# A change to a kernel

A Trainium2 kernel in raw Bass. Each change is traced through the code before it is run; then its result is given, and at the end why.

## The inputs

From the reference program:

~~~python
D_MODEL = 1024
BATCH = 1
SEQ = 128
DEPTH = 2
DEC_BATCH = 1
DEC_SEQ = 512
PAST_LEN = 128
GRID_W = 64
Q_BLOCK = 128
ROPE_THETA = 10000.0
DIFF_HEADS = 4
DIFF_HEAD_DIM = 64
DIFF_V_DIM = 2 * DIFF_HEAD_DIM
DIFF_QK_WIDTH = DIFF_HEADS * 2 * DIFF_HEAD_DIM
DIFF_WIDTH = DIFF_HEADS * DIFF_V_DIM
GQA_HEADS = 8
GQA_KV_HEADS = 2
GQA_HEAD_DIM = 64
GQA_GROUP = GQA_HEADS // GQA_KV_HEADS
GQA_WIDTH = GQA_HEADS * GQA_HEAD_DIM
GQA_KV_WIDTH = GQA_KV_HEADS * GQA_HEAD_DIM
FOURIER_GROUPS = 4
FOURIER_GROUP_DIM = 128
FOURIER_WIDTH = FOURIER_GROUPS * FOURIER_GROUP_DIM
N_BRANCH = 3
BRANCH_WIDTH = 512
IN_SIZES = (DIFF_QK_WIDTH, DIFF_QK_WIDTH, DIFF_WIDTH, GQA_WIDTH, GQA_KV_WIDTH, GQA_KV_WIDTH,
            FOURIER_WIDTH, N_BRANCH * D_MODEL)
IN_COLS = sum(IN_SIZES)
PEER_HEADS = 8
PEER_KEYS = 128
PEER_EXPERTS = PEER_KEYS * PEER_KEYS
PEER_QUERY_DIM = 128
PEER_HALF = PEER_QUERY_DIM // 2
PEER_TOPK = 16
PEER_CHUNK = 128
DEEPNORM_ALPHA = (2 * DEPTH) ** 0.25
def setup_inputs(seed: int = 0) -> dict:
    key = jax.random.key(seed)
    ks = jax.random.split(key, 24)
    def nrm(k, shape, scale):
        return jax.random.normal(k, shape, jnp.float32) * scale
    d = D_MODEL
    return {
        'x_prompt': nrm(ks[0], (BATCH, SEQ, d), 1.0),
        'x_sample': nrm(ks[1], (DEC_BATCH, DEC_SEQ, d), 1.0),
        'cache_diff_k': nrm(ks[2], (DEC_BATCH, DEPTH, PAST_LEN, DIFF_HEADS, 2 * DIFF_HEAD_DIM), 1.0),
        'cache_diff_v': nrm(ks[3], (DEC_BATCH, DEPTH, PAST_LEN, DIFF_HEADS, DIFF_V_DIM), 1.0),
        'cache_gqa_k': nrm(ks[4], (DEC_BATCH, DEPTH, PAST_LEN, GQA_KV_HEADS, GQA_HEAD_DIM), 1.0),
        'cache_gqa_v': nrm(ks[5], (DEC_BATCH, DEPTH, PAST_LEN, GQA_KV_HEADS, GQA_HEAD_DIM), 1.0),
        'c': nrm(ks[6], (DEC_BATCH, d), 1.0),
        'c_ctx': nrm(ks[7], (d,), 1.0),
        'w_mod': nrm(ks[8], (DEPTH, d, 6 * d), 0.5 * d ** -0.5),
        'b_mod': nrm(ks[9], (DEPTH, 6 * d), 0.01),
        'w_in': nrm(ks[10], (DEPTH, d, IN_COLS), d ** -0.5),
        'diff_lam': nrm(ks[11], (DEPTH, 4, DIFF_HEAD_DIM), 0.1),
        'diff_norm_g': 1.0 + nrm(ks[12], (DEPTH, DIFF_V_DIM), 0.01),
        'q_norm_g': 1.0 + nrm(ks[13], (DEPTH, GQA_HEAD_DIM), 0.01),
        'k_norm_g': 1.0 + nrm(ks[14], (DEPTH, GQA_HEAD_DIM), 0.01),
        'w_branch': nrm(ks[15], (DEPTH, N_BRANCH, BRANCH_WIDTH, d), DEEPNORM_BETA * BRANCH_WIDTH ** -0.5),
        'w_out': nrm(ks[16], (DEPTH, d, d), DEEPNORM_BETA * d ** -0.5),
        'ln_g': 1.0 + nrm(ks[17], (DEPTH, 2, d), 0.01),
        'ln_b': nrm(ks[18], (DEPTH, 2, d), 0.01),
        'peer_wq': nrm(ks[19], (DEPTH, d, PEER_HEADS * PEER_QUERY_DIM), d ** -0.5),
        'peer_subkeys': nrm(ks[20], (DEPTH, PEER_HEADS, 2, PEER_KEYS, PEER_HALF), PEER_HALF ** -0.5),
        'peer_u': nrm(ks[21], (DEPTH, PEER_EXPERTS, d), d ** -0.5),
        'peer_v': nrm(ks[22], (DEPTH, PEER_EXPERTS, d), DEEPNORM_BETA),
    }
def setup_inputs(seed=0):
    import zlib
    import numpy as np
    out = dict(_drawn_inputs(seed))
    spreads = {}
    factors = {'cache_diff_k': 7.599,
     'cache_diff_v': 7.265,
     'cache_gqa_k': 8.0,
     'cache_gqa_v': 8.0,
     'b_mod': 3.993,
     'diff_lam': 8.0,
     'diff_norm_g': 8.0,
     'q_norm_g': 8.0,
     'k_norm_g': 5.68}
    for name, (base, spread) in spreads.items():
        noise = np.random.default_rng([zlib.crc32(name.encode()), seed]).standard_normal(out[name].shape)
        drawn = base * np.exp(spread * noise) if base else spread * noise
        out[name] = __import__('jax').numpy.asarray(drawn.astype(out[name].dtype))
    for name, factor in factors.items():
        out[name] = (out[name] * factor).astype(out[name].dtype)
    return out
~~~

## The kernel

This version passes the check below. Parts that the changes do not touch are left out, as marked.

~~~python
from contextlib import ExitStack
from dataclasses import dataclass
import concourse.bass as bass
from concourse import mybir
from concourse.alu_op_type import AluOpType as ALU
F32 = mybir.dt.float32
F32R = mybir.dt.float32r
U32 = mybir.dt.uint32
BF16 = mybir.dt.bfloat16
ACT = mybir.ActivationFunctionType
AX = mybir.AxisListType
P = 128
D = 1024
KC = D // P
LAYERS = 2
NT = 5
T = NT * P
TILES = ((0, 1, 2), (3, 4))
# ... lines 19 to 119 left out
    pm: object
def group_of(t):
    return 0 if t in TILES[0] else 1
def out_step(group, k):
    return (0, 4 * len(TILES[0]))[group] + len(TILES[group]) * k
def layer_at(l, per_layer, n):
    return l * per_layer + n
def trunk(nc, weights, u_rows, v_rows, consts, match_in, x_in, cond, bcol, rows, lnrows, cache_k, cache_v, x_wait,
          y, new_dk, new_dv, new_gk, new_gv, gate_matrix, gate_splits, code_rows):
    ctx = ExitStack()
    with ctx:
        def sem(name):
            return ctx.enter_context(nc.semaphore(name))
        slab_floats = 53200
        slab_at = -(-nc.sbuf_base // 32) * 32
        ctx.enter_context(nc.sbuf_tensor("slab", [P, slab_floats], F32))
        def at(name, shape, offset, dt=F32):
            size = 1
            for s in shape:
                size *= s
            size = size // 2 if dt == BF16 else size
            assert offset + size <= slab_floats, (name, offset, size)
            t = nc.alloc_sbuf_tensor_at(name, [P] + list(shape), dt, offset=slab_at + 4 * offset)
            return t, offset + -(-size // 8) * 8
        o = 0
        const, o = at("const", [NCONST], o)
        row_at = o
        row, o = at("row", [512], o)
        sidx, _ = at("sidx", [NS, P], row_at, U32)
        sgate, _ = at("sgate", [NS, P], row_at + NS * P)
        bc, o = at("bc", [48], o)
        modc, o = at("modc", [48, 2], o)
        cnd, o = at("cnd", [KC, 2], o)
        cnds, o = at("cnds", [KC, 32], o)
        stats, o = at("stats", [NT, 2, 6], o)
        mv, o = at("mv", [NT, 2], o)
# ... lines 156 to 161 stand in the diff
        rinv, o = at("rinv", [4, 2], o)
        rneg, o = at("rneg", [2], o)
        steps_at = o
        steps, _ = at("steps", [TOPK, TOPK], steps_at, BF16)
        o = steps_at + TOPK * TOPK // 2
        masks, o = at("masks", [7], o, U32)
        ring_at = o
        ring, o = at("ring", [RING, SLOT], o)
        ht_at = o
        hT, o = at("hT", [KC, T], o)
        x_at = o
        x, o = at("x", [NT, D], o)
        gate2, o = at("gate2", [2, D], o)
        arena = o
        ring_lo, _ = at("ring_lo", [RING, SLOT], ring_at, F32R)
        hT_lo, _ = at("hT_lo", [KC, T], ht_at, F32R)
        h_hi = [at("h_hi_a", [KC, COLS[0]], x_at, F32R)[0], at("h_hi_b", [KC, COLS[1]], x_at + KC * COLS[0], F32R)[0]]
        def of_group(name, chunks, offset, dt=F32):
            a, t = at(name + "_a", [chunks, COLS[0]], offset, dt)
            b, t = at(name + "_b", [chunks, COLS[1]], t, dt)
            return [a, b], t
        def of_tile(pair, t):
            g = group_of(t)
            return pair[g][:, :, (t - FIRST[g]) * P:(t - FIRST[g]) * P + P]
        z_at = o
        z, o = at("z", [2, NT, 512], o)
        zk, o = at("zk", [NT, P], o)
        q_at = o
        qT, o = of_group("qT", 8, o)
        k_at = o
        kT, o = at("kT", [5, 768], o)
        V, o = at("V", [6, 640], o)
        f_at = o
        fT, o = of_group("fT", 4, o)
        ck_at = o
        ckb, _ = at("ckb", [640], ck_at)
# ... lines 198 to 200 left out
        xn, _ = at("xn", [NT, D], z_at)
# ... lines 202 to 326 left out
        ropes = const[:, C_ROPES:C_ROPES + P].rearrange("p (t f) -> p t f", t=4)
        PS = ctx.enter_context(nc.psum_tensor("PS", [P, 8 * 512], F32))
        def bank(b, a=0, e=512):
            return PS[:, b * 512 + a:b * 512 + e]
        def ln_bank(part, t, h):
            return 4 + (2 * t + h) % 4 if part == 0 else (6, 4, 2, 0, 2)[t] + h
        def query_at(j, size):
            if j < 4:
                return 6 + j // 2, 2 * size * (j % 2)
            return (2 + j % 2 if j < 8 else j % 4), 0
        def merge_banks(group, j):
            n = COLS[group]
            if group == 0:
                return bank(2 * (j % 2), 0, n), bank(2 * (j % 2) + 1, 0, n)
            b = j if j < 4 else j % 2
            return bank(b, 0, n), bank(b, n, 2 * n)
        slot_full = [sem(f"slot_full{i}") for i in range(RING + 1)]
        setup = sem("setup")
        ring_free = sem("ring_free")
        layer_free = sem("layer_free")
        bc_in = sem("bc_in")
        params = sem("params")
        ln1_rows = sem("ln1_rows")
        ln2_rows = sem("ln2_rows")
        kv_stored = sem("kv_stored")
        cond_clear = sem("cond_clear")
        cond_in = sem("cond_in")
        cond_ready = sem("cond_ready")
        mod_full = sem("mod_full")
        mrow_ready = sem("mrow_ready")
        col_full = sem("col_full")
        mod_ready = sem("mod_ready")
        modc_ready = sem("modc_ready")
        diag_ready = sem("diag_ready")
        row_full = sem("row_full")
        row_ready = sem("row_ready")
# ... lines 363 to 368 stand in the diff
        z_full = sem("z_full")
        z_ready = sem("z_ready")
        blk_ready = sem("blk_ready")
        tr_full = sem("tr_full")
        tr_ready = sem("tr_ready")
        f1_full = sem("f1_full")
        f1_ready = sem("f1_ready")
        f2_full = sem("f2_full")
        f2_ready = sem("f2_ready")
        f2_edges = sem("f2_edges")
        lam_sum = sem("lam_sum")
        lam_exp = sem("lam_exp")
        s_full = sem("s_full")
        tail_full = sem("tail_full")
        mx_ready = sem("mx_ready")
        p_ready = sem("p_ready")
        w_ready = sem("w_ready")
        t_full = sem("t_full")
        fifth_ready = sem("fifth_ready")
        pT_ready = sem("pT_ready")
        o_full = sem("o_full")
        o_ready = sem("o_ready")
        dn_ready = sem("dn_ready")
        br_full = sem("br_full")
        br_ready = sem("br_ready")
        x_away = sem("x_away")
        x_back = [sem(f"x_back{t}") for t in range(NT)]
        h_hi_ready = sem("h_hi_ready")
        h_lo_ready = sem("h_lo_ready")
        in_hi_ready = sem("in_hi_ready")
        in_lo_ready = sem("in_lo_ready")
        mhi_ready = sem("mhi_ready")
        mhi_full = [sem(f"mhi_full{i}") for i in range(2)]
        hi_stored = [sem(f"hi_stored{i}") for i in range(2)]
        lo_stored = [sem(f"lo_stored{i}") for i in range(2)]
        mlo_ready = sem("mlo_ready")
        olo_ready = sem("olo_ready")
        keys_full = sem("keys_full")
        mT_hi_ready = sem("mT_hi_ready")
        mT_lo_ready = sem("mT_lo_ready")
        mg_full = sem("mg_full")
        sg_ready = sem("sg_ready")
        mg_done = sem("mg_done")
        out_full = sem("out_full")
        out_done = sem("out_done")
        q_full = sem("q_full")
        q_ready = sem("q_ready")
        sc_full = sem("sc_full")
        score_ready = sem("score_ready")
        best_ready = sem("best_ready")
        sif_ready = sem("sif_ready")
        sif16_ready = sem("sif16_ready")
        exp_ready = sem("exp_ready")
        code_ready = sem("code_ready")
        code_away = sem("code_away")
        code_full = [sem(f"code_full{i}") for i in range(2)]
        match_full = sem("match_full")
        matched_a = sem("matched_a")
        matched_b = sem("matched_b")
        table_full = sem("table_full")
        quad_full = sem("quad_full")
        quad_ready = sem("quad_ready")
        g_stored = [sem(f"g_stored{i}") for i in range(2)]
        g_early = sem("g_early")
        g_front = sem("g_front")
# ... lines 434 to 583 left out
                load_g(1, 1)
                store_gates(NB // 2, NB, g_stored[1])
                sp.wait_ge(h_full, layer_at(l, 2 * NB, 2))
                load(l, PEER + RING)
                with sp.Fori(0, NB // 2 - 2) as i:
                    for u in range(4):
                        b2 = u // 2
                        if u % 2 == 0:
                            sp.wait_ge(h_full, l * (2 * NB) + i * 4 + 2 * (b2 + 2))
                        else:
                            sp.wait_ge(v_full, l * NB + i * 2 + (b2 + 1))
                        sp.dma_start(ring[:, (RING + 1 + u) % RING, :],
                                     weights[bass.ds(l * PER_LAYER + i * 4 + (PEER + RING + 1 + u), 1)]
                                     .rearrange("o p f -> (o p) f")
                                     ).then_inc(slot_full[(RING + 1 + u) % RING], 16)
                        if u % 2 == 0:
                            if u == 0:
                                sp.wait_ge(g_stored[1], layer_at(l, 16 * ND, 16 * ND))
                            sp.wait_ge(weighed, l * NB + i * 2 + (b2 + 1))
                            load_g(i * 2 + (2 + b2), b2)
                for s in range(2 * NB - 3, 2 * NB):
                    old = s - RING
                    if old % 2:
                        sp.wait_ge(h_full, layer_at(l, 2 * NB, 2 * ((old + 1) // 2 + 1)))
                    else:
                        sp.wait_ge(v_full, layer_at(l, NB, old // 2))
                    load(l, PEER + s)
                    if s < 2 * NB - 1:
                        b = s - (2 * NB - 3) + NB - 2
                        sp.wait_ge(weighed, layer_at(l, NB, b - 1))
                        load_g(b, b % 2)
            for t in range(NT):
                sp.wait_ge(layer_done, t + 1)
                sp.dma_start(y[t], x[:, t, :]).then_inc(y_stored, 16)
            sp.wait_ge(y_stored, 16 * NT)
        @block.gpsimd
        def _(pool):
            pool.dma_start(cnd[:, :, :], cond.rearrange("p (k s) -> p k s", s=2)).then_inc(cond_in, 16)
            for t in range(NT):
                pool.dma_start(x[:, t, :], x_in[t]).then_inc(x_away, 16)
            pool.dma_start(const[:, :], consts).then_inc(setup, 16)
            for l in range(LAYERS):
                def one(ap):
                    return ap[l:l + 1]
                pool.dma_start(bc[:, :], one(bcol).rearrange("o p n -> (o p) n")).then_inc(bc_in, 16)
                if l:
                    pool.wait_ge(got_used, N_GATHER * l)
                pool.dma_start(row[:, :], one(rows).rearrange("o n -> (o n)").partition_broadcast(P)).then_inc(params, 16)
                pool.dma_start(ckb[:, :], one(cache_k).rearrange("o p n -> (o p) n")).then_inc(params, 16)
                pool.dma_start(V[:, 5, :], one(cache_v).rearrange("o p n -> (o p) n")).then_inc(params, 16)
                for t in range(NT if l else 0):
                    pool.wait_ge(layer_free, NT * (l - 1) + t + 1)
                    pool.dma_start(x_wait[l, t], x[:, t, :]).then_inc(x_away, 16)
                for k in range(N_IN):
                    p = POSITION[IN_SLOT[k]]
                    pool.wait_ge(in_hi_ready, layer_at(l, N_IN, k + 1))
                    nc.gpsimd.tensor_tensor(ring_lo[:, p, :], ring[:, p, :], in_hi[k % 2][:, :].bitcast(F32),
                                            ALU.subtract).then_inc(in_lo_ready, 1)
                pool.wait_ge(blk_ready, layer_at(l, N_BLK, 2))
                pool.dma_start(one(new_gk).rearrange("o p n -> (o p) n"), zk[:, 0, :]).then_inc(kv_stored, 16)
                pool.wait_ge(z_ready, layer_at(l, N_Z, 5 * 9))
                pool.dma_start(one(new_dk).rearrange("o p n -> (o p) n"), z[:, 0, 0, :]).then_inc(kv_stored, 16)
                pool.dma_start(one(new_dv).rearrange("o p n -> (o p) n"), V[:, 0, 0:512]).then_inc(kv_stored, 16)
                pool.dma_start(one(new_gv).rearrange("o p n -> (o p) n"), V[:, 0, 512:640]).then_inc(kv_stored, 16)
                def slot_lo(g):
                    n = split_slot(0, g)
                    pool.wait_ge(mhi_ready, layer_at(l, N_MHI, g + 1))
                    nc.gpsimd.tensor_tensor(slot_lo_at(n), slot_at(n), mhi[g % 2][:, :].bitcast(F32),
                                            ALU.subtract).then_inc(mlo_ready, 1)
                for g in range(10):
                    slot_lo(g)
                pool.wait_ge(row_full, layer_at(l, 2, 2))
                pool.dma_start(lnr[:, :, :], lnrows[l * 2:l * 2 + 1].rearrange("o a n -> (o a n)")
                               .partition_broadcast(P)).then_inc(ln1_rows, 16)
                for g in range(10, 12):
                    slot_lo(g)
                for group in range(2):
                    pool.wait_ge(mg_full, layer_at(l, N_MG, 24 * group + 24))
                    for t in TILES[group]:
                        pool.dma_start(x_mix[:, t, :], x_wait[l, t] if l else x_in[t]).then_inc(x_back[t], 16)
                pool.wait_ge(out_full, layer_at(l, N_OUT, N_OUT))
                pool.dma_start(match[:, :, :].rearrange("p a k -> p (a k)").bitcast(F32), match_in).then_inc(table_full, 16)
                for t in range(NS + 1, NT):
                    pool.wait_ge(sif_ready, layer_at(l, NT, t + 1))
                    nc.gpsimd.tensor_copy(sif16[:, :, :, :], sif[:, :, :].unsqueeze(3).broadcast_to([P, 16, TOPK, TOPK])
                                          ).then_inc(sif16_ready, 1)
                pool.wait_ge(g_stored[0], layer_at(l, 16 * ND, 16 * ND))
                def gather(phase, k):
                    n = phase * P + k
                    if n == GB // 2:
                        pool.wait_ge(g_stored[1], layer_at(l, 16 * ND, 16 * ND - 16))
                        pool.wait_ge(g_early, 16 * (l + 1))
                        pool.wait_ge(g_front, 16 * (l + 1))
                    if n >= GB:
                        pool.wait_ge(got_used, layer_at(l, N_GATHER, n - GB + 1))
                    pool.indirect_dma_start(
                        out=got[n % GB], out_offset=None,
                        in_=u_rows[:, :] if phase % 2 == 0 else v_rows[:, :],
                        in_offset=bass.IndirectOffsetOnAxis(ap=sidx[:, phase // 2, k:k + 1], axis=0),
                    ).then_inc(got_full[n % GB], 16)
                for phase in range(PHASES):
                    if phase % 2 == 0:
                        pool.wait_ge(sidx_ready, layer_at(l, NS, phase // 2 + 1))
                    for k in range(P):
                        gather(phase, k)
                pool.wait_ge(v_full, layer_at(l, NB, NB))
                pool.dma_start(lnr2[:, :, :], lnrows[l * 2 + 1:l * 2 + 2].rearrange("o a n -> (o a n)")
                               .partition_broadcast(P)).then_inc(ln2_rows, 16)
            pool.wait_ge(kv_stored, 64 * LAYERS)
        @block.tensor
        def _(pe):
            mm = nc.tensor.matmul
            def group(out, pairs):
                for n, (a, b) in enumerate(pairs):
                    last = mm(out, a, b, start=(n == 0), stop=(n == len(pairs) - 1))
                return last
            def turn(out, in_):
                return nc.tensor.transpose(out, in_, ident)
            def mod_product(slot_w, out):
                w = slot_w.rearrange("p (k n) -> p k n", k=KC)
                for c in range(KC):
                    g = c % 4
# ... lines 706 to 712 stand in the diff
                    mm(out, a_hi, b_lo, start=False, stop=False)
                    return mm(out, a_lo, b_hi, start=False, stop=final)
                def modulation(slot, out):
                    wait_slot(pe, l, slot)
                    mod_product(slot_at(slot), out)
                def mod_columns(n, rows, b):
                    pe.wait_ge(mrow_ready, n)
                    for k in range(8):
                        last = turn(bank(b + k // 4, k % 4 * P, k % 4 * P + P), rows[:, k * P:k * P + P])
                    last.then_inc(col_full, 1)
                for k in range(FIRST_MODS):
# ... lines 724 to 729 stand in the diff
                    for t in tiles:
                        pe.wait_ge(xn_ready, layer_at(l, 10, 5 * part + t + 1))
                        for h in range(2):
                            j = 10 * part + 2 * t + h
                            if part == 0 and t >= 2:
                                if h == 0:
                                    pe.wait_ge(hT_ready, layer_at(l, N_HT, t - 1))
                                else:
                                    pe.wait_ge(hT_vector, layer_at(l, N_HTV, t - 1))
                            for c in range(4):
                                last = turn(bank(ln_bank(part, t, h), c * P, c * P + P),
                                            src[:, t - first, (4 * h + c) * P:(4 * h + c + 1) * P])
                            last.then_inc(xT_full, 1)
                ln_turn(0, xn, range(3))
                def modulations(k):
                    if k in COLUMNS_AFTER:
                        mod_columns(layer_at(l, N_COL, COLUMNS_AFTER[k] + 1), mrow, 6)
                    for n in range(16):
                        if IN_SLOT[k] < MOD2_SLOT[n] <= IN_SLOT[k] + MODS_AFTER[k]:
                            if n % 4 == 0 and n:
                                pe.wait_ge(modc_ready, layer_at(l, 4, n // 4))
                            modulation(MOD2_SLOT[n], bank(6 + n % 4 // 2, 256 * (n % 2), 256 * (n % 2) + 256))
                def project(k, turns=()):
                    pe.wait_ge(in_lo_ready, layer_at(l, N_IN, k + 1))
                    w_hi = in_hi[k % 2][:, :].rearrange("p (k n) -> p k n", k=KC)
                    w_lo = ring_lo[:, POSITION[IN_SLOT[k]], :].rearrange("p (k n) -> p k n", k=KC)
                    for t in range(NT):
                        j = 5 * k + t
                        if k == 0:
                            pe.wait_ge(h_lo_ready, layer_at(l, NT, t + 1))
                        if j >= 4:
                            pe.wait_ge(z_ready, layer_at(l, N_Z, j - 3))
                        for c in range(KC):
                            last = three(bank(j % 4, 0, 256), of_tile(h_hi, t)[:, c, :], hT_lo[:, c, t * P:t * P + P],
                                         w_hi[:, c, :], w_lo[:, c, :], c == 0, c == KC - 1)
                        last.then_inc(z_full, 1)
                        if k == 0 and t < 2:
                            ln_turn(0, xn, [t + 3])
# ... lines 768 to 953 left out
                def project_out(grp):
                    pe.wait_ge(mg_done, layer_at(l, N_MG, 24 * grp + 23))
                    tiles = TILES[grp]
# ... lines 957 to 1149 left out
        def _(act):
            A = nc.scalar.activation
            act.wait_ge(cond_in, 16)
            act.wait_ge(cond_clear, 1)
            A(cnds[:, :, 0:2], cnd[:, :, :], ACT.Silu).then_inc(cond_ready, 1)
            def mod_rows(slots, n, dst, src):
                act.wait_ge(mod_full, slots)
                if n is not None:
                    act.wait_ge(col_full, n)
                nc.scalar.copy(dst, src).then_inc(mrow_ready, 1)
            with act.Fori(0, LAYERS) as l:
                def root(k, n, n0=0):
                    act.wait_ge(var_ready, layer_at(l, N_STD, k + 1))
                    A(std[:, n0:n], var[:, n0:n], ACT.Sqrt).then_inc(std_ready, 1)
                def modulate(part, tiles):
                    for t in tiles:
                        s = 0 if t == 0 else 1
                        for h in range(1 if part == 0 else 2):
                            j = 10 * part + 2 * t + h
                            act.wait_ge(xT_full, layer_at(l, N_XT, j + 1))
                            b = ln_bank(part, t, h)
                            for c in range(4):
                                k = 4 * h + c
                                q = 24 * part + k
                                last = A(hT[:, k, t * P:t * P + P], bank(b, c * P, c * P + P), ACT.Identity,
                                         bias=modc[:, q, s:s + 1], scale=modc[:, q + 8, s:s + 1])
                            last.then_inc(hT_ready, 1)
                def in_slot_hi(k):
                    if k < N_IN:
                        wait_slot(act, l, IN_SLOT[k])
                        nc.scalar.copy(in_hi[k % 2][:, :], ring[:, POSITION[IN_SLOT[k]], :]).then_inc(in_hi_ready, 1)
                act.wait_ge(acc_taken, l + 1)
                for n in range(2):
                    mod_rows(layer_at(l, N_MOD, 4 * n + 4), None, mrow_first[n][:, :], PS[:, 1024 * n:1024 * n + 1024])
                root(0, NT)
                in_slot_hi(0)
                act.wait_ge(mod_ready, layer_at(l, 2, 1))
                for t in range(NT):
# ... lines 1188 to 1197 stand in the diff
                A(lamw[:, 2:4], lamw[:, 0:2], ACT.Exp).then_inc(lam_exp, 1)
                def project(k, turns=()):
                    for t in range(NT):
                        for args in turns[t] if turns else ():
                            qk_out(*args)
                        j = 5 * k + t
                        act.wait_ge(z_full, layer_at(l, N_Z, j + 1))
                        src = bank(j % 4, 0, 256)
                        if k < 2:
                            dst = z[:, 0, t, :].rearrange("p (c v d) -> p c v d", c=4, v=2)[:, :, k, :]
                            last = nc.scalar.copy(dst, src.rearrange("p (c d) -> p c d", c=4))
                        elif k == 2:
                            nc.scalar.copy(zk[:, t, :], src[:, 0:P])
                            last = nc.scalar.copy(V[:, t, 512:640], src[:, P:256])
                        else:
                            n = (k - 3) // 2
                            cols = slice(256 * ((k - 3) % 2), 256 * ((k - 3) % 2) + 256)
                            dst = [z[:, 1, t, cols], z[:, 0, t, cols], V[:, t, cols], z[:, 1, t, cols]][n]
                            last = nc.scalar.copy(dst, src)
                        last.then_inc(z_ready, 1)
                    in_slot_hi(k + 2)
                    for n, after in ((2, 1), (3, 4), (4, 7), (5, 9)):
                        if k == after:
                            mod_rows(layer_at(l, N_MOD, 4 * n + 4), layer_at(l, N_COL, n), mrow[:, :], PS[:, 3072:4096])
                tr = [0]
                def qk_out(dst, n, scale=1.0):
                    j = tr[0]
                    act.wait_ge(tr_full, layer_at(l, N_TR, j + 1))
                    src = bank(4 + j % 2, 0, n * P)
                    if dst.ndim == 3:
                        src = src.rearrange("p (c n) -> p c n", c=n)
                    if scale == 1.0:
                        nc.scalar.copy(dst, src).then_inc(tr_ready, 1)
                    else:
                        nc.scalar.mul(dst, src, scale).then_inc(tr_ready, 1)
                    tr[0] += 1
# ... lines 1234 to 1276 left out
                def exps(g):
# ... lines 1278 to 1281 left out
                    for m in range(2):
                        last = A(prob[:, g % 2, m, 0:w], PS[:, s0 + m * 640:s0 + m * 640 + w], ACT.Exp,
                                 bias=nbias[:, g % 2, m:m + 1], scale=-1.0, accum_out=rsum[:, g % 2, m:m + 1])
# ... lines 1285 to 1320 left out
                def sigmoids(group, j):
# ... lines 1322 to 1324 left out
                    A(sg[:, j % 2, 0:COLS[group]], merge_banks(group, j)[1], ACT.Sigmoid).then_inc(sg_ready, 1)
# ... lines 1326 to 1345 left out
                def exp_best(t, b):
                    act.wait_ge(best_ready, l * NT + t + 1)
                    A(b.pw[:, :, :], b.pv[:, :, :], ACT.Exp).then_inc(exp_ready, 1)
                slot_hi(0, 1)
                for j in range(24):
                    if j == 8:
                        for t in range(NT):
                            act.wait_ge(br_full, layer_at(l, N_BR, t + 1))
                            for g in range(2):
                                if t in TILES[g]:
# ... lines 1356 to 1366 left out
                for t in TILES[0]:
                    root(3 + t, t + 1, t)
                for t in TILES[0]:
# ... lines 1370 to 1417 left out
                def one_hot(t, n, side):
# ... lines 1419 to 1423 left out
                    A(h[:, side, :, :].rearrange("p k n -> p (k n)"), bank(4 + side), ACT.Relu
# ... lines 1425 to 1457 left out
                def gelu(b, buf_wait=True):
                    for j in range(2):
# ... lines 1460 to 1462 left out
                        A(act_g[:, j, :], bank(j, 0, TD), ACT.Gelu).then_inc(gelu_ready, 1)
# ... lines 1464 to 1468 left out
                def picked_gelu(s):
                    act.wait_ge(picked_ready, layer_at(l, NS, s + 1))
                    A(weight[:, :], picked[:, :], ACT.Gelu).then_inc(picked_act, 1)
                def block_of(i, u):
                    b = i * 2 + u
                    gelu(b)
                    split_hi((3 + 2 * u) % RING, i + (3 + 2 * u) // RING)
                    weight_hi(b, u)
                    split_hi((4 + 2 * u) % RING, i + (4 + 2 * u) // RING)
                act.wait_ge(g_stored[0], layer_at(l, 16 * ND, 16 * ND))
                split_hi(2, 0)
                gelu(0, False)
                split_hi(3, 0)
                weight_hi(0, 0)
                split_hi(0, 1)
                block_of(0, 1)
                for phase in range(PHASES):
                    first, final = phase * TURNS, phase * TURNS + TURNS
                    with act.Fori(max(first, 1), min(final, NB // 2 - 1)) as i:
                        for u in range(2):
                            block_of(i, u)
                    if phase % 2 == 0:
                        picked_gelu(phase // 2)
                gelu(NB - 2)
                split_hi(3, NB // 2 - 1)
                weight_hi(NB - 2, 0)
                gelu(NB - 1)
                weight_hi(NB - 1, 1)
                root(13, NT)
        @block.vector
        def _(dve):
            tt, ts_, copy = nc.vector.tensor_tensor, nc.vector.tensor_scalar, nc.vector.tensor_copy
            stt = nc.vector.scalar_tensor_tensor
            reduce = nc.vector.tensor_reduce
            nc.vector.memset(cnds[:, :, :], 0.0).then_inc(cond_clear, 1)
            for _ in range(2):
                nc.vector.memset(lamw[:, 10:11], 0.0).then_inc(ring_free, 1)
                dve.drain()
            nc.vector.memset(lamw[:, 10:11], 0.0).then_inc(acc_taken, 1)
            dve.wait_ge(setup, 16)
            for j in range(7):
                nc.vector.memset(masks[:, j:j + 1], 1 << j)
            copy(steps[:, :, :], iota[:, 0:TOPK].unsqueeze(2).broadcast_to([P, TOPK, TOPK]))
            dve.wait_ge(x_away, 16 * NT)
            for l in range(LAYERS):
                def root_wait(k):
                    dve.wait_ge(std_ready, layer_at(l, N_STD, k + 1))
                def statistics(src, tiles=range(NT), all_of=None):
                    for t in tiles:
                        for h in range(2):
                            nc.vector.bn_stats(stats[:, t, h, :], src[:, t, 512 * h:512 * h + 512])
                    aggregate(tiles if all_of is None else all_of)
                def aggregate(tiles=range(NT)):
                    a, e = tiles[0], tiles[-1] + 1
                    dve.drain()
                    for t in tiles:
                        nc.vector.bn_aggr(mv[:, t, :], stats[:, t, :, :].rearrange("p a b -> p (a b)"))
                    dve.drain()
                    ts_(var[:, a:e], mv[:, a:e, 1], EPS, None, ALU.add).then_inc(var_ready, 1)
                def inverse_root(k, tiles=range(NT)):
                    a, e = tiles[0], tiles[-1] + 1
                    root_wait(k)
                    nc.vector.reciprocal(rstd[:, a:e], std[:, a:e])
                    dve.drain()
                def h_low(t):
                    ts = slice(t * P, t * P + P)
                    dve.wait_ge(h_hi_ready, layer_at(l, NT, t + 1))
                    tt(hT_lo[:, :, ts], hT[:, :, ts], of_tile(h_hi, t).bitcast(F32), ALU.subtract).then_inc(h_lo_ready, 1)
                def normalise(t, dst):
                    return ts_(dst, x[:, t, :], mv[:, t, 0:1], rstd[:, t:t + 1], ALU.subtract, ALU.mult)
                def post_norm(src, rows_sb, tiles, done=None):
                    for t in tiles:
                        stt(x[:, t, :], src[:, t, :], mv[:, t, 0:1], rows_sb[:, 0, :], ALU.subtract, ALU.mult)
                    dve.drain()
                    for t in tiles:
                        last = stt(x[:, t, :], x[:, t, :], rstd[:, t:t + 1], rows_sb[:, 1, :], ALU.mult, ALU.add)
                        if done is not None:
                            last.then_inc(done, 1)
                def mod_add(n):
                    dve.wait_ge(col_full, layer_at(l, N_COL, n + 1))
                    at_bank = 2 * n if n < 2 else 6
                    parts = PS[:, 512 * at_bank:512 * at_bank + 1024].rearrange("p (q g r) -> p q r g", q=8, g=4)[:, :, 0:2, :]
                    cols, more = modc[:, 8 * n:8 * n + 8, :], bc[:, 8 * n:8 * n + 8].unsqueeze(2).broadcast_to([P, 8, 2])
                    reduce(cols, parts, AX.X, ALU.add)
                    dve.drain()
                    if n == 1:
                        stt(cols, cols, 1.0, more, ALU.add, ALU.add).then_inc(mod_ready, 1)
                    else:
                        last = tt(cols, cols, more, ALU.add)
                        if n:
# ... lines 1559 to 1569 stand in the diff
                    for c in range(4):
                        k = 4 + c
                        s = 0 if t == 0 else 1
                        last = ts_(hT[:, k, t * P:t * P + P], bank(4 + (2 * t + 1) % 4, c * P, c * P + P),
                                   modc[:, k + 8, s:s + 1], modc[:, k, s:s + 1], ALU.mult, ALU.add)
                    last.then_inc(hT_vector, 1)
                    dve.drain()
                    if t:
                        h_low(t - 1)
                h_low(NT - 1)
                dve.wait_ge(params, layer_at(l, 16 * PARAM_DMAS, 16 * PARAM_DMAS))
                lv = row[:, 0:256].rearrange("p (a b d) -> p a b d", a=2, b=2)
                tt(lamp[:, :, :], lv[:, :, 0, :], lv[:, :, 1, :], ALU.mult)
                dve.drain()
                reduce(lamw[:, 0:2], lamp[:, :, :], AX.X, ALU.add).then_inc(lam_sum, 1)
                dve.wait_ge(lam_exp, l + 1)
                tt(lamw[:, 4:5], lamw[:, 2:3], lamw[:, 3:4], ALU.subtract)
                copy(lamw[:, 6:7], const[:, bass.ds(l * 2 + (C_LAM + 1), 1)])
                dve.drain()
                tt(lamw[:, 4:5], lamw[:, 4:5], const[:, bass.ds(l * 2 + C_LAM, 1)], ALU.add)
                dve.drain()
                ts_(lamw[:, 5:6], lamw[:, 4:5], -1.0, None, ALU.mult)
                def rotary(v, heads):
                    e = v.rearrange("p t h (f two) -> p t h f two", two=2)
                    xe, xo = e[:, :, :, :, 0], e[:, :, :, :, 1]
                    c = ropec.unsqueeze(2).broadcast_to([P, 4, heads, 32])
                    s = ropes.unsqueeze(2).broadcast_to([P, 4, heads, 32])
                    r = [rot[:, n, 0:4 * heads * 32].rearrange("p (t h f) -> p t h f", t=4, h=heads) for n in range(4)]
                    tt(r[0], xe, c, ALU.mult)
                    tt(r[1], xo, s, ALU.mult)
                    tt(r[2], xe, s, ALU.mult)
                    tt(r[3], xo, c, ALU.mult)
                    dve.drain()
                    tt(xe, r[0], r[1], ALU.subtract)
                    return tt(xo, r[2], r[3], ALU.add)
                gq = z[:, 0, :, :].rearrange("p t (h d) -> p (t h) d", d=64)
# ... lines 1606 to 1616 left out
                nc.vector.reciprocal(rstd[:, 0:50], std[:, 0:50])
                dve.drain()
                for v, n0, n, g0 in ((gq, 0, 40, 256), (gk, 40, 10, 320)):
                    tt(v, v, rstd[:, n0:n0 + n].unsqueeze(2).broadcast_to([P, n, 64]), ALU.mult)
# ... lines 1621 to 1652 left out
                def weights_of(g):
# ... lines 1654 to 1663 left out
                    stt(rneg[:, b:b + 1], rinv[:, q, 1:2], lamw[:, 5:6], rsum[:, 0, 0:1], ALU.mult, ALU.mult)
# ... lines 1665 to 1667 left out
                    stt(wd[:, b, 0:w], prob[:, 0, 1, 0:w], rneg[:, b:b + 1], prob[:, 0, 0, 0:w],
# ... lines 1669 to 1722 left out
                def mixed_in(group, j):
                    tiles = TILES[group]
# ... lines 1725 to 1732 left out
                    stt(x_mix[:, t, cols], x_mix[:, t, cols], ALPHA, otmp[:, j % 2, :], ALU.mult, ALU.add).then_inc(out_done, 1)
# ... lines 1734 to 1755 left out
                nc.vector.reciprocal(rstd[:, 0:20], std[:, 0:20])
                dve.drain()
                ts_(rstd[:, 0:20], rstd[:, 0:20], lamw[:, 6:7], None, ALU.mult)
                dve.drain()
                gated(0, 2)
                tt(dv4, dv4, rstd[:, 0:20].rearrange("p (t h) -> p t h", t=NT).unsqueeze(3).broadcast_to([P, NT, 4, P]),
# ... lines 1762 to 1779 left out
                for t in TILES[0]:
                    renormed(t, 3 + t)
                    aggregate([t])
                for t in TILES[0]:
                    inverse_root(6 + t, [t])
                    normalise(t, xn2[:, t, :]).then_inc(xn_ready, 1)
# ... lines 1786 to 1838 left out
                def places(b):
# ... lines 1840 to 1850 left out
                    stt(r, g, -16.0, flat, ALU.mult, ALU.add)
# ... lines 1852 to 1974 left out
                normalise(3, xn2[:, 0, :]).then_inc(xn_ready, 1)
# ... lines 1976 to 1978 left out
                normalise(4, xn2[:, 1, :]).then_inc(xn_ready, 1)
# ... lines 1980 to 2003 left out
                def rows_of(phase, turn, c):
# ... lines 2005 to 2009 left out
                    if phase % 2 == 0:
                        hs = hT[:, :, s * P:s * P + P]
                        stt(b3, b3, 1.0, hs, ALU.mult, ALU.mult,
                            accum_out=pick16[:, c:c + 1]).then_inc(got_used, 1)
                    else:
                        stt(sums[c % 4], b3, weight16[:, c:c + 1], sums[c % 4], ALU.mult, ALU.add).then_inc(got_used, 1)
# ... lines 2016 to 2039 left out
                def mix_row(t):
# ... lines 2041 to 2047 left out
                    stt(x[:, t, :], x[:, t, :], ALPHA, acc[:, 0, :], ALU.mult, ALU.add)
# ... lines 2049 to 2086 left out
                for t in range(ND):
                    stt(x[:, NS + t, :], x[:, NS + t, :], ALPHA, mixed[:, t, :], ALU.mult, ALU.add)
# ... lines 2089 to 2168 left out
def build(nc):
    def dram(name, shape, kind):
        return nc.dram_tensor(name, shape, F32, kind=kind).ap()
    ins = {n: dram(n, s, "ExternalInput") for n, s in (
        ("weights", (LAYERS * PER_LAYER, P, SLOT)), ("u_rows", (LAYERS * EXPERTS, D)),
        ("v_rows", (LAYERS * EXPERTS, D)), ("consts", (P, NCONST)), ("match_in", (P, 512)), ("x_in", (NT, P, D)),
# ... lines 2175 to 2180 left out
    x_wait = dram("x_wait", (LAYERS, NT, P, D), "Internal")
    gate_splits = dram("gate_splits", (2 * N_SPLITS, P, SLOT), "Internal")
    code_rows = dram("code_rows", (P // 4, P, P // 2), "Internal")
    trunk(nc, **ins, **outs, gate_matrix=gate_matrix, x_wait=x_wait, gate_splits=gate_splits, code_rows=code_rows)
def layouts(np, i):
# ... lines 2186 to 2189 left out
    return {
# ... lines 2191 to 2196 left out
        "x_in": np.concatenate([i["x_prompt"].reshape(1, P, D), i["x_sample"].reshape(4, P, D)], 0),
# ... lines 2198 to 2218 left out
~~~

## The check

Each version is built for the chip and then run in the instruction-level simulator with its race detector on. The run must end, and the outputs must be finite and agree with the reference within bounds. A version can fail by a data race, a semaphore race, a deadlock, NaN or inf, wrong values, a read of memory that it has not written, or a refusal by the build. The simulator fills memory that was never written with NaN and refuses most reads of bytes that still belong to an earlier tile.

## Change 1, to the kernel above

~~~diff
--- before.py
+++ after.py
@@ -156,6 +156,7 @@
         var, o = at("var", [64], o)
         std, o = at("std", [64], o)
         rstd, o = at("rstd", [64], o)
+        shift, o = at("shift", [NT], o)
         lamw, o = at("lamw", [16], o)
         nbias, o = at("nbias", [2, 2], o)
         rsum, o = at("rsum", [2, 2], o)
@@ -363,6 +364,7 @@
         var_ready = sem("var_ready")
         std_ready = sem("std_ready")
         xn_ready = sem("xn_ready")
+        shift_ready = sem("shift_ready")
         xT_full = sem("xT_full")
         hT_ready = sem("hT_ready")
         hT_vector = sem("hT_vector")
@@ -706,7 +708,6 @@
                     last = mm(out[32 * g:32 * g + 32, :], cnds[:, c, :], w[:, c, :], start=(c < 4), stop=(c >= 4))
                 last.then_inc(mod_full, 1)
             pe.wait_ge(cond_ready, 1)
-            pe.wait_ge(setup, 16)
             with pe.Fori(0, LAYERS) as l:
                 def three(out, a_hi, a_lo, b_hi, b_lo, first, final):
                     mm(out, a_hi, b_hi, start=first, stop=False)
@@ -724,6 +725,8 @@
                     if k == 4:
                         pe.wait_ge(acc_taken, l + 1)
                     modulation(k, PS[:, 256 * k:256 * k + 256])
+                    if k == 5:
+                        pe.wait_ge(setup, 16)
                     if k in (5, 7):
                         mod_columns(layer_at(l, N_COL, k // 7 + 1), mrow_first[k // 7], 2 * (k // 7))
                 def ln_turn(part, src, tiles, first=0):
@@ -1188,10 +1191,17 @@
                     modulate(0, [t])
                     act.drain()
                     if t == 0:
+                        act.wait_ge(x_away, layer_at(l, 16 * NT, 16 * 3))
+                        act.wait_ge(xn_ready, layer_at(l, 10, 3))
+                    if t == 3:
                         act.wait_ge(x_away, layer_at(l, 16 * NT, 16 * NT))
-                        act.wait_ge(xn_ready, layer_at(l, 10, NT))
                     act.wait_ge(hT_vector, layer_at(l, N_HTV, t + 1))
                     nc.scalar.copy(of_tile(h_hi, t), hT[:, :, t * P:t * P + P]).then_inc(h_hi_ready, 1)
+                    if t == 0:
+                        act.wait_ge(shift_ready, l + 1)
+                    if t < 2:
+                        A(xn[:, t + 3, :], x[:, t + 3, :], ACT.Identity, bias=shift[:, t + 3:t + 4],
+                          scale=rstd[:, t + 3:t + 4]).then_inc(xn_ready, 1)
                     if t == 2:
                         in_slot_hi(1)
                 act.wait_ge(lam_sum, l + 1)
@@ -1559,11 +1569,13 @@
                             last.then_inc(modc_ready, 1)
                 statistics(x)
                 inverse_root(0)
-                for t in range(NT):
+                for t in range(2):
                     normalise(t, xn[:, t, :]).then_inc(xn_ready, 1)
+                stt(shift[:, :], mv[:, :, 0], -1.0, rstd[:, 0:NT], ALU.mult, ALU.mult).then_inc(shift_ready, 1)
                 dve.wait_ge(bc_in, 16 * (l + 1))
                 for n in range(2):
                     mod_add(n)
+                normalise(2, xn[:, 2, :]).then_inc(xn_ready, 1)
                 dve.drain()
                 for t in range(NT):
                     dve.wait_ge(xT_full, layer_at(l, N_XT, 2 * t + 2))
~~~

### Trace

1. The diff, hunk by hunk.
- Slab: `shift` of shape `[NT]`, five fp32 padded to 8 floats, between `rstd` and `lamw`. The allocations chained after it move by 32 bytes.
- Semaphore: new `shift_ready`.
- PE: `pe.wait_ge(setup, 16)` leaves the prologue.
- PE: the same wait returns inside the layer loop, after modulation k = 5 and before `mod_columns`.
- ACT: the `x_away` wait at t = 0 falls from 80 to 48 per layer, and the `xn_ready` wait from 5 to 3. A wait for the full `x_away` is added at t = 3. ACT takes `xn` tiles 3 and 4 as Identity activations with bias `shift` and scale `rstd`.
- DVE: normalises tiles 0 and 1, writes `shift`, does `mod_add(0)` and `mod_add(1)`, then normalises tile 2.

2. Slab growth. `at` rounds 5 up to 8 floats, so 32 bytes are added and 32-byte alignment holds. The arena total depends on lines left out, so the assert against 53200 cannot be evaluated. Growth is small.

3. The `setup` wait. Does PE read `const` before k = 5? `mod_product` reads `cnds` and the slot only. `ident` is first used by `turn` in `mod_columns`, after `if k == 5: pe.wait_ge(setup, 16)`. At k = 7 and in layer 1 the threshold has already been met. That read is covered.

4. Operands of `shift`. `stt(shift[:, :], mv[:, :, 0], -1.0, rstd[:, 0:NT], ALU.mult, ALU.mult)` has shape [128, 5] throughout and computes -mean·rstd. `inverse_root(0)` drains after the reciprocal, and `mv` was drained in `aggregate`. ACT then computes x·rstd − mean·rstd, equal to `normalise` up to rounding. Bias and scale are `[P,1]` fp32 SBUF operands, which ScalarE takes. ACT waits `shift_ready >= l + 1`; there is one increment per layer, so the thresholds are 1 and 2. The values are right.

5. `xn_ready` now has two incrementing engines. Can they interleave? In layer 0 DVE raises 1 and 2, then 3 after `mod_add`. ACT waits for 3 before its first activation, so it raises 4 (tile 3) and 5 (tile 4). PE's waits for tiles 0 to 4 are 1 to 5. The next DVE increment, from `xn2`, makes 6. DVE has by then passed `xT_full >= 2*4+2 = 10`, which PE raises only after `xn_ready` reached 5. In layer 1 the same numbers hold with base 10. No two increments are unordered.

6. Does the new order form a cycle? DVE's tile 2 needs `col_full` 1 and 2. PE posts both in its modulation loop, before `ln_turn(0, xn, range(3))`, and ACT's `mod_rows` come before its tile loop. ACT at t = 0 needs `xn_ready` 3, which is available. PE's `project(0)` at t = 0 needs `h_lo_ready` 1. DVE gives it at its t = 1, after `xT_full` 4, which PE posts in the first `ln_turn`. PE then turns tile 3, needing `xn_ready` 4, given at ACT t = 0. Tile 4 needs 5, given at ACT t = 1 after `hT_vector` 2. All of these progress.

7. Overlaps of `x` and `h_hi`. `h_hi_a` lies at `x_at`, 8·384 = 3072 floats, which is exactly x tiles 0 to 2. `h_hi_b` is 2048 floats over tiles 3 and 4. ACT's copies at t = 0, 1, 2 hit only x tiles 0 to 2, whose last DVE reader is `normalise(2, ...)`, covered by `xn_ready` 3. ACT reads x tile 3 at t = 0 and tile 4 at t = 1. It writes `h_hi_b` first at t = 3, with `act.drain()` in between. Against the compute engines this closes.

8. `xn` lies over `z`. ACT writes tiles 3 and 4 at t = 0 and 1; its first `z` copy comes after its whole tile loop, which has waited for `xT_full` of tile 4. So PE has read `xn` by then.

9. The other readers of x tiles 0 to 2 are the saving DMAs. In layer 1 Pool runs, for t in 0..4, `pool.wait_ge(layer_free, NT*(l-1)+t+1)` and `pool.dma_start(x_wait[l, t], x[:, t, :]).then_inc(x_away, 16)`. All five go on one semaphore, with no wait on `x_away` between them. Does `x_away >= 80 + 48 = 128` mean that DMAs 0, 1 and 2 are done? `layer_free` says that a tile may be taken; no printed line ties it to the completion of an earlier save. All five can therefore be in flight.

10. The Trainium skill's page "DMA: Bandwidth & Descriptors" says that each of 16 engines posts its own +1, that the engines finish independently, and that with DMAs in flight on one semaphore a threshold can be filled by a later DMA's early completions. Example: DMAs 0 and 1 give 32, DMA 2 gives 10 and DMA 3 gives 6. The sum is 48 while six engines' shares of x tile 2 remain unread. Placing both on Pool's queue does not order completion, by the same page.

11. Does another wait cover it? The full wait comes at t = 3, after the h_hi copies for t = 0, 1, 2. DVE's `dve.wait_ge(x_away, 16 * NT)` stands before its layer loop, so it covers only layer 0. `xn_ready` 13 shows that DVE has read x, not that the DMA has. So in layer 1 `nc.scalar.copy(of_tile(h_hi, 0), ...)` can overwrite x tiles being saved. Its access even spans all three tiles: `h_hi_a` is [8, 384] and each chunk takes 128 columns.

12. Layer 0. ACT may meet 48 from any mix of the five initial loads. The data are still safe, since `xn_ready` 3 follows DVE's wait for 80, but the wait itself can still be met by different increments. The old code waited only for the full 80 on this semaphore, where the mix does not matter.

13. The passing code does have a partial threshold, `g_stored[1]` at `16 * ND - 16`; most of the stores that feed it are left out, so whether they are chained is not visible. Elsewhere overlapping DMAs get their own semaphores: `x_back[t]`, `got_full[n % GB]`.

14. Weighing. Values, shapes, the PE order and the two-engine `xn_ready` hold. The fault is the wait for 48 of 80 on `x_away`, fed by five DMAs that nothing orders. As a semaphore ambiguity it is already present at layer 0, before the data overlap of layer 1 that follows from it. The forecast is a semaphore race, with a data race as its consequence; a pass remains possible if the check takes one Pool queue's DMAs as finishing in order.

Verdict before the run: it fails with a semaphore race (chance of passing: 24 in 100).

### Result

The version failed with a semaphore race.

~~~text
SemaphoreRace: Activation (I-22816) waits for semaphore $156 x_away >= 128, which can be met by Pool (I-3498) (incremented it to 96), Pool (I-3500) (incremented it to 112), Pool (I-3502) (incremented it to 128) and also by Pool (I-3502) (incremented it to 128), Pool (I-3504) (incremented it to 144), Pool (I-3506) (incremented it to 160): on hardware the wait may pass after either.
~~~

## Trying a fix

Steps 9 to 11 found it: 128 is layer 1's 80 + 48, and Pool's five saves raise `x_away` to 96 through 160 unchained. The repair can order saves 3 and 4 after 0 to 2; a Pool wait does so and keeps ACT's early threshold.

~~~diff
--- before.py
+++ after.py
@@ -635,4 +635,6 @@
                 pool.dma_start(V[:, 5, :], one(cache_v).rearrange("o p n -> (o p) n")).then_inc(params, 16)
                 for t in range(NT if l else 0):
+                    if t == 3:
+                        pool.wait_ge(x_away, layer_at(l, 16 * NT, 16 * 3))
                     pool.wait_ge(layer_free, NT * (l - 1) + t + 1)
                     pool.dma_start(x_wait[l, t], x[:, t, :]).then_inc(x_away, 16)
~~~

At Pool's new wait only 80 + 48 has been issued, so 128 means saves 0 to 2 are complete; increments to 144 and 160 follow them. No cycle arises, since those saves need nothing later. In layer 0 all five loads precede ACT's wait through DVE's wait for 80 and `xn_ready`, and the message names only layer 1. The remaining risk is a strict count there or a hidden race on the relocated tiles; a pass is likely. Chance of passing: 87 in 100.

The patched version passed the check.

The pass confirms that chaining the saves removes the ambiguity; the patched version was not run on a chip. It cures the fault: Pool's wait at `t == 3` puts saves 3 and 4 after 0 to 2, and ACT keeps its early threshold. It gives up the overlap between those two groups of saves and holds back Pool's later work. Asking for the full 80 per layer at ACT's t = 0 would also serve, without that threshold.

## Why change 1 failed

Unless other waits already make the threshold certain, a DMA increment that a wait did not count is safe only if it is ordered after the wait or after the increments counted. The two later saves were ordered after neither; the message shows it. Before the change ACT waited for all five, a total that no subset reaches.

A chip could be harmed: `h_hi_a` covers x tiles 0 to 2, so the ACT copy can overwrite a tile still being saved, and `x_wait` later feeds `x_mix`. That is inferred from the code; no run on a chip is shown.

The trace in hindsight. Steps 9 to 11 decided it, and they hold.

Step 12 is false in "the wait itself can still be met by different increments", and step 14 in "already present at layer 0". ACT's `root(0, NT)` waits on `var_ready`, which DVE raises only after waiting for 80, so all five loads are in before ACT asks for 48. The patch leaves the layer 0 loads unchained, and the patched version passed.

Step 13's "Elsewhere overlapping DMAs get their own semaphores" is false: in each layer `params` takes three and `kv_stored` four.

Step 8's `xT_full` wait for tile 4 is 9 in layer 0, the first half; `hT_vector` 5 covers the second.

The data race forecast as a consequence was not reported by either run. Step 2's arena, the end of step 9 on `layer_free`, and step 13's `g_stored[1]` rested on left-out lines; the patched version keeps `shift` and passed, so the space doubt is settled.

To carry over. When a wait is lowered to part of the count of a semaphore that several in-flight DMAs share, check whether a different subset of them can reach it; order the uncounted DMAs after the counted ones or after the wait, or give each set that is waited for separately its own semaphore. Before calling an earlier trip ambiguous, check whether another wait already orders all the increments.
